# A change to a kernel

A Trainium2 kernel in Tile for eight cores. Each change is traced through the code before it is run; then its result is given, and at the end why.

## The inputs

From the reference program:

~~~python
D_MODEL = 2048
BATCH = 1
SEQ = 256
DEPTH = 1
RET_HEADS = 4
RET_HEAD_DIM = 256
RET_WIDTH = RET_HEADS * RET_HEAD_DIM
RET_CHUNK = 128
RET_ROPE_THETA = 10000.0
MOBA_HEADS = 8
MOBA_HEAD_DIM = 128
MOBA_WIDTH = MOBA_HEADS * MOBA_HEAD_DIM
MOBA_BLOCK = 256
MOBA_TOPK = 3
MOBA_Q_CHUNK = 64
ROPE_THETA = 500000.0
ROT_DIM = MOBA_HEAD_DIM // 4
D_FF = 5632
CONV_WIDTH = 3
EPS = 1e-6
IN_SIZES = (RET_WIDTH, RET_WIDTH, RET_WIDTH, RET_WIDTH,
            MOBA_WIDTH, MOBA_WIDTH, MOBA_WIDTH,
            D_MODEL, D_MODEL)
IN_TOTAL = sum(IN_SIZES)
kernel_name = "hybrid_retention_moba_convffn"
_drawn_inputs = setup_float32
def setup_float32(seed: int = 0) -> dict:
    key = jax.random.key(0)
    ks = jax.random.split(key, 14)
    f32 = jnp.float32
    def normal(k, shape, scale):
        return jax.random.normal(k, shape, f32) * scale
    def gain(k, shape):
        return 1.0 + 0.05 * jax.random.normal(k, shape, f32)
    return {
        "x": jax.random.normal(ks[0], (BATCH, SEQ, D_MODEL), f32),
        "attn_norm_w": gain(ks[1], (DEPTH, D_MODEL)),
        "w_in": normal(ks[2], (DEPTH, D_MODEL, IN_TOTAL), D_MODEL ** -0.5),
        "ret_norm_w": gain(ks[3], (DEPTH, RET_WIDTH)),
        "w_ret_up": normal(ks[4], (DEPTH, RET_WIDTH, D_MODEL), RET_WIDTH ** -0.5),
        "w_moba_up": normal(ks[5], (DEPTH, MOBA_WIDTH, D_MODEL), MOBA_WIDTH ** -0.5),
        "w_out": normal(ks[6], (DEPTH, D_MODEL, D_MODEL), D_MODEL ** -0.5),
        "ffn_norm_w": gain(ks[7], (DEPTH, D_MODEL)),
        "w_ffn_up": normal(ks[8], (DEPTH, D_MODEL, 2 * D_FF), D_MODEL ** -0.5),
        "conv_w": normal(ks[9], (DEPTH, CONV_WIDTH, 2 * D_FF), CONV_WIDTH ** -0.5),
        "conv_b": normal(ks[10], (DEPTH, 2 * D_FF), 0.01),
        "w_ffn_down": normal(ks[11], (DEPTH, D_FF, D_MODEL), D_FF ** -0.5),
        "final_norm_w": gain(ks[12], (D_MODEL,)),
    }
def setup_float32(seed=0):
    import zlib
    import numpy as np
    out = dict(_drawn_inputs(seed))
    spreads = {}
    factors = {'ret_norm_w': 3.491, 'conv_b': 8.0}
    for name, (base, spread) in spreads.items():
        noise = np.random.default_rng([zlib.crc32(name.encode()), seed]).standard_normal(out[name].shape)
        drawn = base * np.exp(spread * noise) if base else spread * noise
        out[name] = __import__('jax').numpy.asarray(drawn.astype(out[name].dtype))
    for name, factor in factors.items():
        out[name] = (out[name] * factor).astype(out[name].dtype)
    return out
def setup_inputs():
    return {k: jnp.asarray(v).astype(jnp.bfloat16) for k, v in setup_float32(0).items()}
~~~

## The kernel

This version passes the check below.

~~~python
import math
from contextlib import ExitStack
import ml_dtypes
import numpy as np
from concourse import bass, mybir
from concourse.libnrt import PhysicalAddress, logical_to_physical_core_id
from concourse.kernels.custom_comms.operand import DstId, remote_transfer
BF = mybir.dt.bfloat16
F32 = mybir.dt.float32
F16 = mybir.dt.float16
ACTF = mybir.ActivationFunctionType
ALU = mybir.AluOpType
AX = mybir.AxisListType
EPS = 1e-6
GROUPS = [list(range(8))]
CORES = ("core_a", "core_b", "hbm")
def input_shard_spec():
    return {
        "w_ret_up": (None, None, CORES),
        "w_moba_up": (None, None, CORES),
        "w_out": (None, None, CORES),
        "w_ffn_down": (None, CORES, None),
        "ret_norm_w": (None, CORES),
        "ffn_norm_w": (None, CORES),
        "final_norm_w": (CORES,),
    }
def _tables():
    pos = np.arange(256, dtype=np.float32)
    f = np.float32(10000.0) ** (-np.arange(0, 256, 2, dtype=np.float32) / np.float32(256))
    ang = (pos[:, None] * f[None, :]).T
    cos, sin = np.cos(ang).astype(np.float32), np.sin(ang).astype(np.float32)
    f2 = np.float32(500000.0) ** (-np.arange(0, 32, 2, dtype=np.float32) / np.float32(32))
    ang2 = (pos[:, None] * f2[None, :]).T
    c2, s2 = np.cos(ang2).astype(np.float32), np.sin(ang2).astype(np.float32)
    rotm = np.concatenate([np.concatenate([c2, c2], 0), np.concatenate([-s2, s2], 0)], 1)
    perm = np.zeros((32, 32), np.float32)
    for m in range(32):
        perm[(m + 16) % 32, m] = 1.0
    i = np.arange(128, dtype=np.float64)
    dec = np.zeros((4, 128, 256), np.float64)
    for h in range(4):
        lg = np.log1p(-np.exp2(-5.0 - h))
        d = i[None, :] - i[:, None]
        diag = np.where(d >= 0, np.exp(lg * np.maximum(d, 0)), 0.0)
        dec[h, :, 0:128] = diag
        dec[h, :, 128:256] = np.exp(lg * (128 + d))
    dec /= 16.0
    tri = np.where(i[None, :] <= i[:, None], 0.0, -1e30)
    return cos, sin, rotm.astype(np.float32), perm, dec.astype(np.float32).reshape(512, 256), tri
def _phys(arm):
    base = arm.logical - arm.logical % 8
    return [logical_to_physical_core_id(base + r, arm.node_id_4 & 1, trn_type="TRN2") for r in range(8)]
def kernel(tc, ins, outs):
    with ExitStack() as es:
        _body(es, tc, ins, outs[0])
def _body(es, tc, ins, out):
    nc = tc.nc
    sb = es.enter_context(tc.sbuf_pool(name="sb", bufs=1))
    big = es.enter_context(tc.sbuf_pool(name="big", bufs=1))
    tmp = es.enter_context(tc.sbuf_pool(name="tmp", bufs=2))
    psp = es.enter_context(tc.psum_pool(name="psp", bufs=8))
    PE, V, S, G, SP = nc.tensor, nc.vector, nc.scalar, nc.gpsimd, nc.sync
    ET = mybir.EngineType
    def T(name, shape, dt=BF):
        return sb.tile(shape, dt, name=name)
    def bank(name, shape, dt=F32):
        return psp.tile(shape, dt, name=name, tag="b")
    def after(inst, target):
        tc.add_manual_dep(inst.ins, target.ins.name, mybir.DependencyInfo(mybir.DependencyClass.Sync, mybir.DependencyReason.DATA))
    cos, sin, rotm, perm, dec, tri = _tables()
    eye = np.eye(128, dtype=np.float32)
    d_idb = nc.inline_tensor(np.concatenate([eye, tri], 1).astype(ml_dtypes.bfloat16), name="c_idb")
    d_rope = nc.inline_tensor((0.25 * np.concatenate([cos, sin], axis=1)).astype(np.float16), name="c_rope")
    d_rotm = nc.inline_tensor(rotm.astype(np.float16), name="c_rotm")
    d_perm = nc.inline_tensor(perm.astype(ml_dtypes.bfloat16), name="c_perm")
    d_dec = nc.inline_tensor((16.0 * dec).astype(np.float16), name="c_dec")
    x = ins["x"][0]
    w_in = ins["w_in"][0].rearrange("(k p) c -> p k c", p=128)
    w_up = ins["w_ffn_up"][0].rearrange("(k p) c -> p k c", p=128)
    Q1 = T("Q1", [128, 2, 256])
    K1 = T("K1", [128, 2, 256])
    VV = T("VV", [128, 2, 2, 128])
    RG = T("RG", [128, 2, 128])
    MQ = T("MQ", [128, 256])
    MK = T("MK", [128, 256])
    ag1r = T("ag1r", [128, 8, 256])
    ag1m = T("ag1m", [128, 8, 256])
    ag2 = [T(f"ag2_{t}", [128, 8, 2, 128]) for t in range(2)]
    ag3 = [T(f"ag3_{t}", [128, 8, 2, 128]) for t in range(2)]
    agss = T("agss", [128, 8, 2], F32)
    ag5s = [T(f"ag5s_{t}", [128, 8, 3], F32) for t in range(2)]
    shared = [Q1, K1, VV, RG, MQ, MK, ag1r, ag1m, *ag2, *ag3, agss, *ag5s]
    cc = es.enter_context(tc.collective(replica_groups=GROUPS, shared_outs=[t[:] for t in shared], sems=20))
    sems = list(cc.sems)
    es.enter_context(tc.manual_schedule(engines={ET.PE, ET.SP, ET.Activation, ET.DVE, ET.Pool}))
    wz = T("wz", [128, 128])
    V.memset(wz[:], 0.0)
    vt = T("vt", [19, 128])
    cvt = T("cvt", [8, 704])
    def warm(n):
        wm = bank("wm", [128, 128])
        for i in range(n):
            PE.matmul(wm[:], wz[:], wz[:], start=True, stop=True)
    warm(34)
    wact = T("wact", [128, 1], F32)
    S.activation(out=wact[:], in_=wz[:, 0:1], func=ACTF.Exp)
    pidv = V.partition_id()
    WIN = 3
    hist = []
    def load(out_, in_, hold=None, win=WIN):
        d = SP.dma_start(out=out_, in_=in_)
        if win and len(hist) >= win:
            after(d, hist[-win])
        if hold is not None:
            after(d, hold)
        hist.append(d)
        return d
    idt = T("idt", [128, 2, 128])
    idb, trib = idt[:, 0, :], idt[:, 1, :]
    SP.dma_start(out=idt[:], in_=d_idb[:, :].rearrange("p (a c) -> p a c", a=2))
    xs = big.tile([128, 2, 2048], BF, name="xs", tag="xs")
    for j in range(4):
        (S, SP, S, SP)[j].dma_start(
            out=xs[:, :, j * 512:(j + 1) * 512],
            in_=x.rearrange("(t p) d -> p t d", p=128)[:, :, j * 512:(j + 1) * 512],
        )
        if j == 1:
            SP.dma_start(out=vt[0:16, :], in_=ins["attn_norm_w"][0].rearrange("(k c) -> k c", c=128))
    pid = SP.partition_id()
    par = pid % 2
    wbig = big.tile([128, 3, 16, 256], BF, name="wbig", tag="wbig")
    w1, w2, w3 = wbig[:, 0], wbig[:, 1], wbig[:, 2]
    off = pid * 128 + par * 896
    def load_w(w, o):
        for j in range(4):
            ks = slice(4 * j, 4 * j + 4)
            load(w[:, ks, :], w_in[:, ks, bass.ds(o, 256)], win=None)
    load_w(w3, off + 4096)
    idf = T("idf", [128, 128], F32)
    V.tensor_copy(out=idf[:], in_=idb)
    rotm_t = T("rotm", [32, 2, 256], F16)
    S.dma_start(out=rotm_t[:], in_=d_rotm[:, :].rearrange("p (a t) -> p a t", a=2))
    prm = T("prm", [32, 32])
    S.dma_start(out=prm[:], in_=d_perm[:, :])
    load_w(w1, off)
    ropeh = T("ropeh", [128, 2, 256], F16)
    SP.dma_start(out=ropeh[:], in_=d_rope[:, :].rearrange("p (a t) -> p a t", a=2))
    load_w(w2, off + 2048)
    dect = T("dect", [128, 256], F16)
    SP.dma_start(out=dect[:], in_=d_dec[bass.ds((pid // 2) * 128, 128), :])
    wmv = T("wmv", [128, 16, 128])
    small = []
    wgr = T("wgr", [128, 16, 256])
    wgm = T("wgm", [128, 16, 256])
    small.append(lambda: SP.dma_start(out=vt[16:17, :], in_=ins["ret_norm_w"][:, :]))
    small.append(lambda: SP.dma_start(out=vt[17:19, :], in_=ins["ffn_norm_w"][0].rearrange("(k c) -> k c", c=128)))
    cw, cb = ins["conv_w"][0], ins["conv_b"]
    ca, cbo = pid * 704, pid * 704 + 5632
    xo = T("xo", [128, 2, 256])
    for s in range(4):
        row = (cw[s:s + 1] if s < 3 else cb)[0].rearrange("(h c) -> h c", h=2)
        small.append(lambda s=s, row=row: SP.dma_start(out=cvt[2 * s:2 * s + 2, :], in_=row[:, bass.ds(ca, 704)]))
    def smalls(n):
        for _ in range(min(n, len(small))):
            small.pop(0)()
    def stream(w, src, n):
        step = w.shape[1] // n
        for j in range(n):
            ks = slice(step * j, step * j + step)
            load(w[:, ks, :], src(ks))
            smalls(1)
    wmu = T("wmu", [128, 8, 256])
    wru = T("wru", [128, 8, 256])
    stream(wmv, lambda ks: w_in[:, ks, bass.ds(pid * 128 + 6144, 128)], 4)
    stream(wgr, lambda ks: w_in[:, ks, bass.ds(pid * 256 + 7168, 256)], 4)
    stream(wgm, lambda ks: w_in[:, ks, bass.ds(pid * 256 + 9216, 256)], 4)
    stream(wmu, lambda ks: ins["w_moba_up"][0].rearrange("(k p) c -> p k c", p=128)[:, ks, :], 2)
    stream(wru, lambda ks: ins["w_ret_up"][0].rearrange("(k p) c -> p k c", p=128)[:, ks, :], 2)
    smalls(99)
    onf = T("onf", [128, 128], F32)
    V.memset(onf[:], 1.0)
    onb = T("onb", [128, 1])
    V.memset(onb[:], 1.0)
    mhalf = T("mhalf", [128, 2], F32)
    V.memset(mhalf[:], -0.5)
    def bcast(dst, src, pattern="R p f -> S p R f", rearrange=False):
        sem = sems.pop(0)
        kw = {"rearrange" if rearrange else "repeat": pattern}
        inc = cc.remote_dma_broadcast_einops(dst, src, remote_sem=sem, **kw)
        trig = cc.last_trigger
        cc.wait_inc(sem, inc, acquire=[dst])
        return trig
    def pair_send(plan, acquire):
        sem = sems.pop(0)
        for arm in tc.SwitchCoreId([mybir.EngineType.Pool], n=128):
            ph = _phys(arm)
            me = arm.logical % 8
            trs, e = [], 0
            for other, dst, src, n in plan(me % 2):
                pa = PhysicalAddress.from_phys(ph[me ^ 1] if other else ph[me])
                trs.append(remote_transfer(
                    dst_ids=[DstId(rid=arm.pa.rid, pnc=pa.pnc)], dma_engine_mask=((1 << n) - 1) << e,
                    remote_sem=sem.sem, src=src, dst=dst))
                e += n
            cc.remote_dma_fused(trs)
        cc.wait_inc(sem, 16, acquire=acquire)
    def rsqrt(dst, ssum, scale, n):
        v = tmp.tile([128, n], F32, name="rsq_v", tag="rsq_v")
        V.tensor_scalar(out=v[:], in0=ssum, scalar1=scale, scalar2=EPS, op0=ALU.mult, op1=ALU.add)
        G.tensor_tensor(out=dst, in0=v[:], in1=mhalf[:, 0:n], op=ALU.pow)
    def diags(col):
        dgs = []
        for t in range(2):
            dg = tmp.tile([128, 128], F32, name="dg", tag="dg")
            V.tensor_scalar(out=dg[:], in0=idf[:], scalar1=col[:, t:t + 1], scalar2=None, op0=ALU.mult)
            dgs.append(dg)
        return dgs
    def bcast_rows(dgs, name):
        ps = bank(name, [128, 256])
        for t in range(2):
            PE.matmul(ps[:, t * 128:(t + 1) * 128], onf[:], dgs[t][:], start=True, stop=True)
        return ps
    pg = bank("pg", [128, 128], BF)
    gn = T("gn", [128, 16], F32)
    xT = big.tile([128, 16, 256], BF, name="xT", tag="xT")
    ss = T("ss", [128, 2, 2], F32)
    q3p = bank("q3p", [128, 2, 256])
    trs = []
    def transposes(j):
        tr = bank("tr", [128, 4, 256], BF)
        trs.append(tr)
        for kk in range(4):
            k = 4 * j + kk
            for t in range(2):
                PE.transpose(tr[:, kk, t * 128:(t + 1) * 128], xs[:, t, k * 128:(k + 1) * 128], idb)
        if j == 0:
            PE.transpose(pg[:, 0:16], vt[0:16, :], idt[0:16, 0, 0:16])
            V.tensor_copy(out=gn[:], in_=pg[:, 0:16])
    def evac(j, n):
        for kk in range(4):
            k = 4 * j + kk
            if kk >= n:
                S.activation(out=xT[:, k, :], in_=trs[j][:, kk, :], func=ACTF.Copy, scale=gn[:, k:k + 1])
            else:
                V.tensor_scalar(out=xT[:, k, :], in0=trs[j][:, kk, :], scalar1=gn[:, k:k + 1], scalar2=None, op0=ALU.mult)
    def squares(h, t):
        junk = tmp.tile([128, 1024], BF, name="junk", tag="junk", bufs=1)
        S.activation(out=junk[:], in_=xs[:, t, h * 1024:(h + 1) * 1024], func=ACTF.Square, accum_out=ss[:, t, h:h + 1])
    def proj_T(ps, w, j):
        for kk in range(4):
            k = 4 * j + kk
            for c in range(2):
                mm = PE.matmul(ps[:, c, :], w[:, k, c * 128:(c + 1) * 128], xT[:, k, :], start=(k == 0 and c == 0), stop=(k == 15 and c == 1))
        return mm
    def proj_N(ps, w, j):
        for kk in range(4):
            k = 4 * j + kk
            for t in range(2):
                PE.matmul(ps[:, t, :], xT[:, k, t * 128:(t + 1) * 128], w[:, k, :], start=(k == 0 and t == 0), stop=(k == 15 and t == 1))
    for j in range(4):
        transposes(j)
    for h in range(2):
        for t in range(2):
            squares(h, t)
    for j in range(4):
        evac(j, 4)
    for j in range(4):
        proj_T(q3p, w3, j)
    sst = T("sst", [128, 2], F32)
    V.tensor_reduce(out=sst[:], in_=ss[:], axis=AX.X, op=ALU.add)
    rstd = T("rstd", [128, 2], F32)
    rsqrt(rstd[:], sst[:], 1.0 / 2048, 2)
    dgs = diags(rstd)
    qs = T("qs", [32, 2, 256])
    S.activation(out=qs[:], in_=q3p[0:32], func=ACTF.Copy)
    q1p = bank("q1p", [128, 2, 256])
    proj_T(q1p, w1, 0)
    t3 = [big.tile([32, 2, 256], F32, name=f"t3{a}", tag=f"f2{a}") for a in "ab"]
    for c in range(2):
        V.tensor_tensor(out=t3[0][:, c, :], in0=q3p[0:32, c, :], in1=rotm_t[:, 0, :], op=ALU.mult)
    rsp = bcast_rows(dgs, "rsp")
    rsb = T("rsb", [128, 256], F32)
    S.activation(out=rsb[:], in_=rsp[:], func=ACTF.Copy)
    psw = bank("psw", [32, 2, 256])
    PE.matmul(psw[:], prm[:], qs[:], start=True, stop=True)
    for c in range(2):
        V.tensor_tensor(out=t3[1][:, c, :], in0=psw[:, c, :], in1=rotm_t[:, 1, :], op=ALU.mult)
    V.tensor_tensor(out=t3[0][:], in0=t3[0][:], in1=t3[1][:], op=ALU.add)
    qk3 = T("qk3", [128, 2, 256])
    for c in range(2):
        V.tensor_tensor(out=qk3[:, c, :], in0=q3p[:, c, :], in1=rsb[:], op=ALU.mult)
    for c in range(2):
        V.tensor_tensor(out=qk3[0:32, c, :], in0=t3[0][:, c, :], in1=rsb[0:32], op=ALU.mult)
    def plan3(p):
        d = MQ if p == 0 else MK
        return [(0, d[:], qk3[:, p], 8), (1, d[:], qk3[:, 1 - p], 8)]
    pair_send(plan3, [MQ[:], MK[:]])
    for j in range(1, 4):
        proj_T(q1p, w1, j)
    rp = big.tile([128, 2, 256], F32, name="rope", tag="rope")
    for a in range(2):
        V.tensor_tensor(out=rp[:, a, :], in0=ropeh[:, a, :], in1=rsb[:], op=ALU.mult)
    qk1 = T("qk1", [128, 2, 256])
    t1 = big.tile([128, 2, 256], F32, name="t1", tag="f2a")
    t2 = big.tile([128, 2, 256], F32, name="t2", tag="f2b")
    for c in range(2):
        V.tensor_tensor(out=t1[:, c, :], in0=q1p[:, c, :], in1=rp[:, 0, :], op=ALU.mult)
        V.tensor_tensor(out=t2[:, c, :], in0=q1p[:, 1 - c, :], in1=rp[:, 1, :], op=ALU.mult)
    V.tensor_tensor(out=qk1[:, 0, :], in0=t1[:, 0, :], in1=t2[:, 0, :], op=ALU.subtract)
    V.tensor_tensor(out=qk1[:, 1, :], in0=t1[:, 1, :], in1=t2[:, 1, :], op=ALU.add)
    V.tensor_copy(out=xo[:], in_=xs[:, :, bass.ds(pidv * 256, 256)])
    def plan1(p):
        d = Q1 if p == 0 else K1
        return [(0, d[:], qk1[:], 8), (1, d[:], qk1[:], 8)]
    pair_send(plan1, [Q1[:], K1[:]])
    w2p = bank("w2p", [128, 2, 256])
    proj_N(w2p, w2, 0)
    proj_N(w2p, w2, 1)
    ms = bank("ms", [128, 384])
    PE.matmul(ms[:, 0:128], MQ[:, 0:128], MK[:, 0:128], start=True, stop=False)
    PE.matmul(ms[:, 128:384], MQ[:, 128:256], MK[:], start=False, stop=False)
    PE.matmul(ms[:, 0:128], idb, trib, start=False, stop=False)
    PE.matmul(ms[:, 256:384], idb, trib, start=False, stop=True)
    mx = T("mx", [128, 2], F32)
    V.reduce_max(out=mx[:, 0:1], in_=ms[:, 0:128], axis=AX.X)
    V.reduce_max(out=mx[:, 1:2], in_=ms[:, 128:384], axis=AX.X)
    sc = 128.0 ** -0.5
    nmx = T("nmx", [128, 2], F32)
    V.tensor_scalar(out=nmx[:], in0=mx[:], scalar1=-sc, scalar2=None, op0=ALU.mult)
    pexp = big.tile([128, 384], F32, name="pexp", tag="f2b")
    sm = T("sm", [128, 2], F32)
    S.activation(out=pexp[:, 0:128], in_=ms[:, 0:128], func=ACTF.Exp, bias=nmx[:, 0:1], scale=sc, accum_out=sm[:, 0:1])
    S.activation(out=pexp[:, 128:384], in_=ms[:, 128:384], func=ACTF.Exp, bias=nmx[:, 1:2], scale=sc, accum_out=sm[:, 1:2])
    rsm = T("rsm", [128, 2], F32)
    V.reciprocal(out=rsm[:], in_=sm[:])
    pb = T("pb", [128, 384])
    V.tensor_scalar(out=pb[:, 0:128], in0=pexp[:, 0:128], scalar1=rsm[:, 0:1], scalar2=None, op0=ALU.mult)
    V.tensor_scalar(out=pb[:, 128:384], in0=pexp[:, 128:384], scalar1=rsm[:, 1:2], scalar2=None, op0=ALU.mult)
    proj_N(w2p, w2, 2)
    proj_N(w2p, w2, 3)
    w2s = T("w2s", [128, 2, 2, 128])
    for t in range(2):
        S.activation(out=w2s[:, :, t, :], in_=w2p[:, t, :].rearrange("p (h c) -> p h c", h=2), func=ACTF.Copy, scale=rstd[:, t:t + 1])
    def plan2(p):
        if p == 0:
            return [(0, VV[:], w2s[:], 8), (1, VV[:, 0], w2s[:, 1], 4), (1, VV[:, 1], w2s[:, 0], 4)]
        return [(0, RG[:], w2s[:, 1], 8), (1, RG[:], w2s[:, 0], 8)]
    pair_send(plan2, [VV[:], RG[:]])
    sp_ = bank("sp_", [128, 384])
    for c in range(2):
        PE.matmul(sp_[:, 0:256], K1[:, c, 0:128], Q1[:, c, :], start=(c == 0), stop=False)
    for c in range(2):
        PE.matmul(sp_[:, 256:384], K1[:, c, 128:256], Q1[:, c, 128:256], start=False, stop=(c == 1))
    sT = T("sT", [128, 384])
    V.tensor_tensor(out=sT[:, 0:256], in0=sp_[:, 0:256], in1=dect[:], op=ALU.mult)
    V.tensor_tensor(out=sT[:, 256:384], in0=sp_[:, 256:384], in1=dect[:, 0:128], op=ALU.mult)
    mvp = bank("mvp", [128, 2, 128])
    for k in range(16):
        for t in range(2):
            PE.matmul(mvp[:, t, :], xT[:, k, t * 128:(t + 1) * 128], wmv[:, k, :], start=(k == 0 and t == 0), stop=(k == 15 and t == 1))
    mv = T("mv", [128, 2, 128])
    for t in range(2):
        S.activation(out=mv[:, t, :], in_=mvp[:, t, :], func=ACTF.Copy, scale=rstd[:, t:t + 1])
    tg = {}
    def gates():
        for name, wt in (("gr", wgr), ("gm", wgm)):
            gp = bank(name + "p", [128, 2, 256])
            for k in range(16):
                for c in range(2):
                    PE.matmul(gp[:, c, :], wt[:, k, c * 128:(c + 1) * 128], xT[:, k, :], start=(k == 0 and c == 0), stop=(k == 15 and c == 1))
                    yield
            gs = T(name + "s", [128, 2, 256])
            for c in range(2):
                V.tensor_tensor(out=gs[:, c, :], in0=gp[:, c, :], in1=rsb[:], op=ALU.mult)
            th = T(name + "t", [128, 2, 256])
            S.activation(out=th[:], in_=gs[:], func=ACTF.Tanh, scale=0.5)
            tg[name] = th
    gen = gates()
    def fill(n):
        for _ in range(n):
            if next(gen, 1) is not None:
                break
    pT = bank("pT", [128, 384], BF)
    for i in range(3):
        PE.transpose(pT[:, i * 128:(i + 1) * 128], pb[:, i * 128:(i + 1) * 128], idb)
    pTs = T("pTs", [128, 384])
    V.tensor_copy(out=pTs[:], in_=pT[:])
    rth = T("rth", [128, 2, 128])
    S.activation(out=rth[:], in_=RG[:], func=ACTF.Tanh, scale=0.5)
    gsl = T("gsl", [128, 2, 128])
    V.scalar_tensor_tensor(out=gsl[:], in0=rth[:], scalar=1.0, in1=RG[:], op0=ALU.add, op1=ALU.mult)
    pv = bank("pv", [128, 32], BF)
    PE.transpose(pv[:, 0:19], vt[:], idt[0:19, 0, 0:19])
    vn = T("vn", [128, 3], F32)
    V.tensor_copy(out=vn[:], in_=pv[:, 16:19])
    rnh = T("rnh", [128, 1], F32)
    V.tensor_scalar(out=rnh[:], in0=vn[:, 0:1], scalar1=0.5, scalar2=None, op0=ALU.mult)
    op_ = bank("op_", [128, 2, 256])
    PE.matmul(op_[:, 0, :], sT[:, 0:128], VV[:, :, 0, :], start=True, stop=False)
    PE.matmul(op_[:, 1, :], sT[:, 128:256], VV[:, :, 0, :], start=False, stop=False)
    PE.matmul(op_[:, 1, :], sT[:, 256:384], VV[:, :, 1, :], start=False, stop=True)
    rss = T("rss", [128, 2], F32)
    for t in range(2):
        junk = tmp.tile([128, 1024], BF, name="junk", tag="junk", bufs=1)
        S.activation(out=junk[:, 0:256], in_=op_[:, t, :], func=ACTF.Square, accum_out=rss[:, t:t + 1])
    rr = T("rr", [128, 2], F32)
    rsqrt(rr[:], rss[:], 1.0 / 256, 2)
    og = T("og", [128, 2, 128])
    for t in range(2):
        V.scalar_tensor_tensor(out=og[:, t, :], in0=op_[:, t, 0:128], scalar=rr[:, t:t + 1], in1=gsl[:, t, :], op0=ALU.mult, op1=ALU.mult)
    om = bank("om", [128, 256])
    PE.matmul(om[:, 0:128], mv[:, 0, :], pTs[:, 0:128], start=True, stop=False)
    PE.matmul(om[:, 128:256], mv[:, 0, :], pTs[:, 128:256], start=False, stop=False)
    PE.matmul(om[:, 128:256], mv[:, 1, :], pTs[:, 256:384], start=False, stop=True)
    paym = T("paym", [128, 256])
    S.activation(out=paym[:], in_=om[:], func=ACTF.Copy)
    bcast(ag1m[:], paym[:])
    fill(12)
    cvp = bank("cvp", [128, 64], BF)
    for i in range(5):
        PE.transpose(cvp[:, 8 * i:8 * i + 8], cvt[:, i * 128:(i + 1) * 128], idt[0:8, 0, 0:8])
    PE.transpose(cvp[0:64, 40:48], cvt[:, 640:704], idt[0:8, 0, 0:8])
    PE.transpose(cvp[:, 48:56], cvt[:, 576:704], idt[0:8, 0, 0:8])
    vc = T("vc", [128, 11, 4], F32)
    cvv = cvp[:, 0:56].rearrange("p (i s h) -> p i s h", s=4, h=2)
    for h in range(2):
        half = 0.5 if h == 0 else 1.0
        V.tensor_scalar(out=vc[:, 5 * h:5 * h + 5, :], in0=cvv[:, 0:5, :, h], scalar1=half, scalar2=None, op0=ALU.mult)
        V.tensor_scalar(out=vc[64 * h:64 * h + 64, 10, :], in0=cvv[64 * h:64 * h + 64, 5 + h, :, h], scalar1=half, scalar2=None, op0=ALU.mult)
    xop = bank("xop", [128, 2, 256], BF)
    for c in range(2):
        for t in range(2):
            PE.transpose(xop[:, c, t * 128:(t + 1) * 128], xo[:, t, c * 128:(c + 1) * 128], idb)
    xoT = T("xoT", [128, 2, 256])
    S.activation(out=xoT[:], in_=xop[:], func=ACTF.Copy)
    xoW = T("xoW", [128, 2, 256])
    hfw = T("hfw", [128, 2], F32)
    V.tensor_scalar(out=hfw[:], in0=vn[:, 1:3], scalar1=0.5, scalar2=None, op0=ALU.mult)
    for c in range(2):
        V.tensor_scalar(out=xoW[:, c, :], in0=xop[:, c, :], scalar1=vn[:, 1 + c:2 + c], scalar2=None, op0=ALU.mult)
    fill(14)
    ogp = bank("ogp", [128, 256], BF)
    for t in range(2):
        PE.transpose(ogp[:, t * 128:(t + 1) * 128], og[:, t, :], idb)
    payr = T("payr", [128, 256])
    V.tensor_scalar(out=payr[:], in0=ogp[:], scalar1=rnh[:], scalar2=None, op0=ALU.mult)
    g1r = bcast(ag1r[:], payr[:])
    fill(99)
    wo = T("wo", [128, 16, 256])
    wu = T("wu", [128, 16, 1472])
    for j in range(2):
        ks = slice(8 * j, 8 * j + 8)
        load(wo[:, ks, :], ins["w_out"][0].rearrange("(k p) c -> p k c", p=128)[:, ks, :], hold=g1r)
    def load_u(c0, c1, n, holds):
        holds = list(holds)
        for h, o in ((0, ca), (1, cbo)):
            for j in range(n):
                ks = slice(16 // n * j, 16 // n * (j + 1))
                load(wu[:, ks, 768 * h + c0:768 * h + c1], w_up[:, ks, bass.ds(o + c0, c1 - c0)], hold=holds.pop(0) if holds else None)
    mg = [T(f"mg{t}", [128, 2, 128]) for t in range(2)]
    h2 = []
    def up_mm(name, w, src, tk):
        ps = [bank(name, [128, 128]) for _ in range(2)]
        for c in range(2):
            for k in range(8):
                PE.matmul(ps[c][:], w[:, k, c * 128:(c + 1) * 128], src[:, k, tk], start=(k == 0), stop=(k == 7))
        return ps
    for t in range(2):
        tk = slice(t * 128, (t + 1) * 128)
        um = up_mm("um", wmu, ag1m, tk)
        a2 = tmp.tile([128, 2, 128], F32, name="a2", tag="a2")
        for c in range(2):
            V.scalar_tensor_tensor(out=a2[:, c, :], in0=tg["gm"][:, c, tk], scalar=1.0, in1=um[c][:], op0=ALU.add, op1=ALU.mult)
        ur = up_mm("ur", wru, ag1r, tk)
        a1 = tmp.tile([128, 2, 128], F32, name="a1", tag="a1")
        for c in range(2):
            V.scalar_tensor_tensor(out=a1[:, c, :], in0=tg["gr"][:, c, tk], scalar=1.0, in1=ur[c][:], op0=ALU.add, op1=ALU.mult)
            last = V.tensor_tensor(out=mg[t][:, c, :], in0=a1[:, c, :], in1=a2[:, c, :], op=ALU.add)
        h2.append(last)
        bcast(ag2[t][:], mg[t][:], "R p c f -> S p R c f")
    warm(12)
    x1 = [T(f"x1_{t}", [128, 2, 128], F32) for t in range(2)]
    x1w = [T(f"x1w{t}", [128, 2, 128]) for t in range(2)]
    ssx = T("ssx", [128, 2], F32)
    sxp = bank("sxp", [128, 2])
    h3 = []
    sqs = []
    for t in range(2):
        tk = slice(t * 128, (t + 1) * 128)
        yo = [bank("yo", [128, 128]) for _ in range(2)]
        for c in range(2):
            for k in range(16):
                PE.matmul(yo[c][:], wo[:, k, c * 128:(c + 1) * 128], ag2[t][:, k // 2, k % 2, :], start=(k == 0), stop=(k == 15))
            last = V.scalar_tensor_tensor(out=x1w[t][:, c, :], in0=yo[c][:], scalar=hfw[:, c:c + 1], in1=xoW[:, c, tk], op0=ALU.mult, op1=ALU.add)
        h3.append(last)
        for c in range(2):
            V.scalar_tensor_tensor(out=x1[t][:, c, :], in0=yo[c][:], scalar=0.5, in1=xoT[:, c, tk], op0=ALU.mult, op1=ALU.add)
        bcast(ag3[t][:], x1w[t][:], "R p c f -> S p R c f")
        sq = tmp.tile([128, 2, 128], BF, name="sq", tag="sq")
        S.activation(out=sq[:], in_=x1[t][:], func=ACTF.Square)
        sqs.append(sq)
    for t in range(2):
        for c in range(2):
            PE.matmul(sxp[:, t:t + 1], sqs[t][:, c, :], onb[:], start=(t == 0 and c == 0), stop=(t == 1 and c == 1))
    hs = V.tensor_copy(out=ssx[:], in_=sxp[:])
    g3s = bcast(agss[:], ssx[:])
    load_u(0, 256, 4, [h2[0], h2[1], h2[1], h3[0], hs])
    load_u(256, 704, 4, [])
    wd = big.tile([128, 6, 2048], BF, name="wd", tag="wbig")
    wdn = ins["w_ffn_down"][0]
    for k in range(5):
        load(wd[:, k, :], wdn[k * 128:(k + 1) * 128, :])
    load(wd[0:64, 5, :], wdn[640:704, :])
    fwb = T("fwb", [128, 256])
    SP.dma_start(out=fwb[:], in_=ins["final_norm_w"][:].partition_broadcast(128))
    s3 = T("s3", [128, 2], F32)
    r3 = T("r3", [128, 2], F32)
    r3b = T("r3b", [128, 256], F32)
    def norm3():
        V.tensor_reduce(out=s3[:], in_=agss[:].rearrange("p r t -> p t r"), axis=AX.X, op=ALU.add)
        rsqrt(r3[:], s3[:], 1.0 / 2048, 2)
        r3p = bcast_rows(diags(r3), "r3p")
        V.tensor_copy(out=r3b[:], in_=r3p[:])
    act = T("act", [128, 6, 256])
    G.memset(act[64:128, 5, :], 0.0)
    G.memset(wd[64:128, 5, :], 0.0)
    def ffn_mm(lhs, up, t):
        for k in range(16):
            PE.matmul(up[:, t * 128:(t + 1) * 128], lhs(k), ag3[t][:, k // 2, k % 2, :], start=(k == 0), stop=(k == 15))
    post = []
    done = set()
    def finish(i):
        if i >= 0 and i not in done:
            done.add(i)
            post[i][2]()
    def ffn_post(up, idx, kind, k, late):
        u = tmp.tile([128, 258], BF, name="u", tag="u", bufs=3)
        cv = lambda s: vc[:, idx, s:s + 1]
        y = tmp.tile([128, 256], F32, name="y", tag="y", bufs=3)
        V.memset(u[:, 0:2], 0.0)
        if post:
            post[-1][0]()
        if late:
            finish(len(post) - 2)
            post[-1][1]()
            if post[-1][3] == "b":
                finish(len(post) - 1)
        V.tensor_tensor(out=u[:, 2:258], in0=up[:], in1=r3b[:], op=ALU.mult)
        S.activation(out=y[:], in_=u[:, 2:258], func=ACTF.Identity, bias=cv(3), scale=cv(2))
        if post and not late:
            post[-1][1]()
            finish(len(post) - 2)
        st = {}
        def tap1():
            V.scalar_tensor_tensor(out=y[:], in0=u[:, 1:257], scalar=cv(1), in1=y[:], op0=ALU.mult, op1=ALU.add)
        def tap0():
            o = y
            if kind != "a":
                o = st["z"] = tmp.tile([128, 256], BF, name="z", tag="z", bufs=2)
            n = 64 if kind == "t" else 0
            if kind != "b":
                V.scalar_tensor_tensor(out=y[0:n or 128], in0=u[0:n or 128, 0:256], scalar=cv(0)[0:n or 128], in1=y[0:n or 128], op0=ALU.mult, op1=ALU.add)
                th = st["th"] = tmp.tile([128, 256], F32, name="th", tag="th", bufs=2)
                S.activation(out=th[0:n or 128], in_=y[0:n or 128], func=ACTF.Tanh)
            if kind != "a":
                V.scalar_tensor_tensor(out=o[n:128], in0=u[n:128, 0:256], scalar=cv(0)[n:128], in1=y[n:128], op0=ALU.mult, op1=ALU.add)
        def fin_():
            n = 64 if kind == "t" else 128
            if kind != "b":
                g = gs_[k] = tmp.tile([128, 256], BF, name="g", tag="g", bufs=5)
                V.scalar_tensor_tensor(out=g[0:n], in0=st["th"][0:n], scalar=1.0, in1=y[0:n], op0=ALU.add, op1=ALU.mult)
            if kind != "a":
                V.tensor_tensor(out=act[0:n, k, :], in0=gs_[k][0:n], in1=st["z"][128 - n:128], op=ALU.mult)
        post.append((tap1, tap0, fin_, kind))
    def flush():
        finish(len(post) - 2)
        post[-1][0]()
        post[-1][1]()
        finish(len(post) - 1)
    def lhs_of(i, h):
        return lambda k: wu[:, k, 768 * h + i * 128:768 * h + (i + 1) * 128]
    gs_ = {}
    first = [bank("up", [128, 256]) for _ in range(4)]
    def first_mm(h, ts):
        for t_ in ts:
            for k0 in range(0, 16, 4):
                for i in range(2):
                    for t in t_:
                        for k in range(k0, k0 + 4):
                            PE.matmul(first[2 * h + i][:, t * 128:(t + 1) * 128], lhs_of(i, h)(k), ag3[t][:, k // 2, k % 2, :],
                                      start=(k == 0 and t == 0), stop=(k == 15 and t == 1))
    first_mm(0, ((0,), (1,)))
    norm3()
    G.tensor_copy(out=wu[:, :, 704:768], in_=wu[:, :, 1408:1472])
    for i in range(2):
        ffn_post(first[i], i, "a", i, False)
    first_mm(1, ((0, 1),))
    for i in range(2):
        ffn_post(first[2 + i], 5 + i, "b", i, False)
    mid = [bank("up", [128, 256]) for _ in range(3)]
    for k0 in range(0, 16, 4):
        for j in range(3):
            for t in range(2):
                for k in range(k0, k0 + 4):
                    PE.matmul(mid[j][:, t * 128:(t + 1) * 128], lhs_of(2 + j, 0)(k), ag3[t][:, k // 2, k % 2, :],
                              start=(k == 0 and t == 0), stop=(k == 15 and t == 1))
    for j in range(3):
        ffn_post(mid[j], 2 + j, "a", 2 + j, False)
    for kind, i in (("b", 2), ("b", 3), ("t", 5), ("b", 4)):
        up = bank("up", [128, 256])
        for t in range(2):
            ffn_mm(lhs_of(i, kind == "b"), up, t)
        ffn_post(up, 10 if kind == "t" else 5 + i, kind, i, True)
    flush()
    P = (((0, 256),), ((0, 192), (192, 64)))
    sndb = big.tile([128, 2, 2048], BF, name="sndb", tag="xs")
    otb = big.tile([128, 2, 8, 256], BF, name="otb", tag="xT")
    fin = T("fin", [128, 2], F32)
    fs = T("fs", [128, 2, 3], F32)
    V.memset(fs[:], 0.0)
    V.memset(fs[:, :, 2:3], 256 * EPS)
    x2w = big.tile([128, 2, 256], BF, name="x2w", tag="rope")
    wdv = wd[:].rearrange("p k (s f) -> p k s f", s=8)
    KO = (0, 1, 2, 3, 5, 4)
    def part(buf, o, w):
        return buf[:, 8 * o:8 * o + 8 * w].rearrange("p (s f) -> p s f", s=8)
    rs4 = [[part(ag2[t][:].rearrange("p r c f -> p (r c f)"), o, w) for o, w in P[t]] for t in range(2)]
    ag5 = (ag1r, ag1m)
    def down(t, u):
        tk = slice(t * 128, (t + 1) * 128)
        o, w = P[t][u]
        n = 4 if w == 64 else 2
        grp = [(s0, bank("dp", [128, n, w])) for s0 in range(0, 8, n)]
        for ks in (KO[:4], KO[4:]):
            for i, (s0, dp) in enumerate(grp):
                for k in ks:
                    PE.matmul(dp[:], act[:, k, tk], wdv[:, k, s0:s0 + n, o:o + w], start=(k == 0), stop=(k == KO[-1]))
                if len(ks) == 4 and i == 1:
                    yield 0
        dst = part(sndb[:, t], o, w)
        for i, (s0, dp) in enumerate(grp):
            if i % 2 == 0:
                V.tensor_copy(out=dst[:, s0:s0 + n], in_=dp[:])
            else:
                S.activation(out=dst[:, s0:s0 + n], in_=dp[:], func=ACTF.Copy)
        bcast(rs4[t][u], dst, "R p S f -> S p R f", rearrange=True)
    def gather(t, u):
        o, w = P[t][u]
        x2 = bank("x2", [128, w])
        for c in range(2):
            lo, hi = max(o, c * 128), min(o + w, c * 128 + 128)
            if lo < hi:
                PE.matmul(x2[:, lo - o:hi - o], x1[t][:, c, :], idf[:, lo - c * 128:hi - c * 128], start=(lo == o), stop=False)
        for r in range(8):
            PE.matmul(x2[:], idb, rs4[t][u][:, r, :], start=False, stop=(r == 7))
        junk = tmp.tile([128, 1024], BF, name="junk", tag="junk", bufs=1)
        src = x2w[:, t, o:o + w]
        last = o + w == 256
        def square():
            S.activation(out=junk[:, 0:w], in_=x2[:], func=ACTF.Square, accum_out=fs[:, t, u:u + 1])
        if last:
            square()
        mul = V.scalar_tensor_tensor(out=src, in0=x2[:], scalar=2048.0 ** 0.5, in1=fwb[:, o:o + w], op0=ALU.mult, op1=ALU.mult)
        if last:
            bcast(ag5s[t][:], fs[:, t, :])
        else:
            square()
        bcast(ag5[t][:, :, o:o + w], src)
        return mul
    def scale(t):
        fsum = T(f"fsum{t}", [128, 1], F32)
        V.tensor_reduce(out=fsum[:], in_=ag5s[t][:].rearrange("p r o -> p (r o)"), axis=AX.X, op=ALU.add)
        G.tensor_tensor(out=fin[:, t:t + 1], in0=fsum[:], in1=mhalf[:, 0:1], op=ALU.pow)
    def store(t):
        f = fin[:, t:t + 1]
        S.activation(out=otb[:, t, 0:2], in_=ag5[t][:, 0:2], func=ACTF.Copy, scale=f)
        V.tensor_scalar(out=otb[:, t, 2:8], in0=ag5[t][:, 2:8], scalar1=f, scalar2=None, op0=ALU.mult)
    def write(t, hold=None):
        d = SP.dma_start(out=out[0, t * 128:(t + 1) * 128, :], in_=otb[:, t].rearrange("p s f -> p (s f)"))
        if hold is not None:
            after(d, hold)
    for _ in down(0, 0):
        pass
    d10 = down(1, 0)
    next(d10)
    gather(0, 0)
    scale(0)
    for _ in d10:
        pass
    for _ in down(1, 1):
        pass
    store(0)
    gather(1, 0)
    x5 = gather(1, 1)
    write(0, x5)
    scale(1)
    store(1)
    write(1)
~~~

## The check

Each version is built for the chip and then run in the instruction-level simulator with its race detector on. The run must end, and the outputs must be finite and agree with the reference within bounds. A version can fail by a data race, a semaphore race, a deadlock, NaN or inf, wrong values, a read of memory that it has not written, or a refusal by the build. The simulator fills memory that was never written with NaN and refuses most reads of bytes that still belong to an earlier tile. Tile gives a tile its slot at its first write; tiles of one tag take their slots in the order in which the code first writes them, while other ready work may be reordered; a deadlock over slots is found when the kernel is built.

## Change 1, to the kernel above

~~~diff
--- before.py
+++ after.py
@@ -364,17 +364,15 @@
     tg = {}
     def gates():
         for name, wt in (("gr", wgr), ("gm", wgm)):
-            gp = bank(name + "p", [128, 2, 256])
-            for k in range(16):
-                for c in range(2):
-                    PE.matmul(gp[:, c, :], wt[:, k, c * 128:(c + 1) * 128], xT[:, k, :], start=(k == 0 and c == 0), stop=(k == 15 and c == 1))
+            gs = T(name + "s", [128, 2, 256])
+            th = tg[name] = T(name + "t", [128, 2, 256])
+            for c in range(2):
+                gp = bank(name + "p", [128, 256])
+                for k in range(16):
+                    PE.matmul(gp[:], wt[:, k, c * 128:(c + 1) * 128], xT[:, k, :], start=(k == 0), stop=(k == 15))
                     yield
-            gs = T(name + "s", [128, 2, 256])
-            for c in range(2):
-                V.tensor_tensor(out=gs[:, c, :], in0=gp[:, c, :], in1=rsb[:], op=ALU.mult)
-            th = T(name + "t", [128, 2, 256])
-            S.activation(out=th[:], in_=gs[:], func=ACTF.Tanh, scale=0.5)
-            tg[name] = th
+                V.tensor_tensor(out=gs[:, c, :], in0=gp[:], in1=rsb[:], op=ALU.mult)
+                S.activation(out=th[:, c, :], in_=gs[:, c, :], func=ACTF.Tanh, scale=0.5)
     gen = gates()
     def fill(n):
         for _ in range(n):
@@ -451,12 +449,11 @@
     for j in range(2):
         ks = slice(8 * j, 8 * j + 8)
         load(wo[:, ks, :], ins["w_out"][0].rearrange("(k p) c -> p k c", p=128)[:, ks, :], hold=g1r)
-    def load_u(c0, c1, n, holds):
-        holds = list(holds)
-        for h, o in ((0, ca), (1, cbo)):
-            for j in range(n):
-                ks = slice(16 // n * j, 16 // n * (j + 1))
-                load(wu[:, ks, 768 * h + c0:768 * h + c1], w_up[:, ks, bass.ds(o + c0, c1 - c0)], hold=holds.pop(0) if holds else None)
+    def load_u(h, c0, c1, holds):
+        o = (ca, cbo)[h]
+        for j in range(4):
+            ks = slice(4 * j, 4 * j + 4)
+            load(wu[:, ks, 768 * h + c0:768 * h + c1], w_up[:, ks, bass.ds(o + c0, c1 - c0)], hold=holds[j] if j < len(holds) else None)
     mg = [T(f"mg{t}", [128, 2, 128]) for t in range(2)]
     h2 = []
     def up_mm(name, w, src, tk):
@@ -475,6 +472,7 @@
         a1 = tmp.tile([128, 2, 128], F32, name="a1", tag="a1")
         for c in range(2):
             V.scalar_tensor_tensor(out=a1[:, c, :], in0=tg["gr"][:, c, tk], scalar=1.0, in1=ur[c][:], op0=ALU.add, op1=ALU.mult)
+        for c in range(2):
             last = V.tensor_tensor(out=mg[t][:, c, :], in0=a1[:, c, :], in1=a2[:, c, :], op=ALU.add)
         h2.append(last)
         bcast(ag2[t][:], mg[t][:], "R p c f -> S p R c f")
@@ -499,20 +497,6 @@
         sq = tmp.tile([128, 2, 128], BF, name="sq", tag="sq")
         S.activation(out=sq[:], in_=x1[t][:], func=ACTF.Square)
         sqs.append(sq)
-    for t in range(2):
-        for c in range(2):
-            PE.matmul(sxp[:, t:t + 1], sqs[t][:, c, :], onb[:], start=(t == 0 and c == 0), stop=(t == 1 and c == 1))
-    hs = V.tensor_copy(out=ssx[:], in_=sxp[:])
-    g3s = bcast(agss[:], ssx[:])
-    load_u(0, 256, 4, [h2[0], h2[1], h2[1], h3[0], hs])
-    load_u(256, 704, 4, [])
-    wd = big.tile([128, 6, 2048], BF, name="wd", tag="wbig")
-    wdn = ins["w_ffn_down"][0]
-    for k in range(5):
-        load(wd[:, k, :], wdn[k * 128:(k + 1) * 128, :])
-    load(wd[0:64, 5, :], wdn[640:704, :])
-    fwb = T("fwb", [128, 256])
-    SP.dma_start(out=fwb[:], in_=ins["final_norm_w"][:].partition_broadcast(128))
     s3 = T("s3", [128, 2], F32)
     r3 = T("r3", [128, 2], F32)
     r3b = T("r3b", [128, 256], F32)
@@ -522,8 +506,6 @@
         r3p = bcast_rows(diags(r3), "r3p")
         V.tensor_copy(out=r3b[:], in_=r3p[:])
     act = T("act", [128, 6, 256])
-    G.memset(act[64:128, 5, :], 0.0)
-    G.memset(wd[64:128, 5, :], 0.0)
     def ffn_mm(lhs, up, t):
         for k in range(16):
             PE.matmul(up[:, t * 128:(t + 1) * 128], lhs(k), ag3[t][:, k // 2, k % 2, :], start=(k == 0), stop=(k == 15))
@@ -570,7 +552,7 @@
                 g = gs_[k] = tmp.tile([128, 256], BF, name="g", tag="g", bufs=5)
                 V.scalar_tensor_tensor(out=g[0:n], in0=st["th"][0:n], scalar=1.0, in1=y[0:n], op0=ALU.add, op1=ALU.mult)
             if kind != "a":
-                V.tensor_tensor(out=act[0:n, k, :], in0=gs_[k][0:n], in1=st["z"][128 - n:128], op=ALU.mult)
+                (G if k < 2 else V).tensor_tensor(out=act[0:n, k, :], in0=gs_[k][0:n], in1=st["z"][128 - n:128], op=ALU.mult)
         post.append((tap1, tap0, fin_, kind))
     def flush():
         finish(len(post) - 2)
@@ -581,7 +563,15 @@
         return lambda k: wu[:, k, 768 * h + i * 128:768 * h + (i + 1) * 128]
     gs_ = {}
     first = [bank("up", [128, 256]) for _ in range(4)]
+    def row_sums():
+        for t in range(2):
+            for c in range(2):
+                PE.matmul(sxp[:, t:t + 1], sqs[t][:, c, :], onb[:], start=(t == 0 and c == 0), stop=(t == 1 and c == 1))
+        hs = V.tensor_copy(out=ssx[:], in_=sxp[:])
+        bcast(agss[:], ssx[:])
+        return hs
     def first_mm(h, ts):
+        r = None
         for t_ in ts:
             for k0 in range(0, 16, 4):
                 for i in range(2):
@@ -589,7 +579,23 @@
                         for k in range(k0, k0 + 4):
                             PE.matmul(first[2 * h + i][:, t * 128:(t + 1) * 128], lhs_of(i, h)(k), ag3[t][:, k // 2, k % 2, :],
                                       start=(k == 0 and t == 0), stop=(k == 15 and t == 1))
-    first_mm(0, ((0,), (1,)))
+                if h == 0 and t_ == (0,) and k0 == 0:
+                    r = row_sums()
+        return r
+    load_u(0, 0, 256, [h2[0], h2[1], h2[1], h3[0]])
+    hs = first_mm(0, ((0,), (1,)))
+    load_u(1, 0, 256, [hs])
+    for h in range(2):
+        load_u(h, 256, 704, [])
+    wd = big.tile([128, 6, 2048], BF, name="wd", tag="wbig")
+    wdn = ins["w_ffn_down"][0]
+    for k in range(5):
+        load(wd[:, k, :], wdn[k * 128:(k + 1) * 128, :])
+    load(wd[0:64, 5, :], wdn[640:704, :])
+    fwb = T("fwb", [128, 256])
+    SP.dma_start(out=fwb[:], in_=ins["final_norm_w"][:].partition_broadcast(128))
+    G.memset(act[64:128, 5, :], 0.0)
+    G.memset(wd[64:128, 5, :], 0.0)
     norm3()
     G.tensor_copy(out=wu[:, :, 704:768], in_=wu[:, :, 1408:1472])
     for i in range(2):
@@ -597,20 +603,23 @@
     first_mm(1, ((0, 1),))
     for i in range(2):
         ffn_post(first[2 + i], 5 + i, "b", i, False)
-    mid = [bank("up", [128, 256]) for _ in range(3)]
-    for k0 in range(0, 16, 4):
-        for j in range(3):
-            for t in range(2):
-                for k in range(k0, k0 + 4):
-                    PE.matmul(mid[j][:, t * 128:(t + 1) * 128], lhs_of(2 + j, 0)(k), ag3[t][:, k // 2, k % 2, :],
-                              start=(k == 0 and t == 0), stop=(k == 15 and t == 1))
-    for j in range(3):
-        ffn_post(mid[j], 2 + j, "a", 2 + j, False)
-    for kind, i in (("b", 2), ("b", 3), ("t", 5), ("b", 4)):
+    def chunked(tiles, h):
+        ps = [bank("up", [128, 256]) for _ in tiles]
+        for k0 in range(0, 16, 4):
+            for j, i in enumerate(tiles):
+                for t in range(2):
+                    for k in range(k0, k0 + 4):
+                        PE.matmul(ps[j][:, t * 128:(t + 1) * 128], lhs_of(i, h)(k), ag3[t][:, k // 2, k % 2, :],
+                                  start=(k == 0 and t == 0), stop=(k == 15 and t == 1))
+        for j, i in enumerate(tiles):
+            ffn_post(ps[j], 5 * h + i, "ab"[h], i, False)
+    chunked((2, 3, 4), 0)
+    chunked((2, 3), 1)
+    for kind, i in (("t", 5), ("b", 4)):
         up = bank("up", [128, 256])
         for t in range(2):
             ffn_mm(lhs_of(i, kind == "b"), up, t)
-        ffn_post(up, 10 if kind == "t" else 5 + i, kind, i, True)
+        ffn_post(up, 10 if kind == "t" else 5 + i, kind, i, False)
     flush()
     P = (((0, 256),), ((0, 192), (192, 64)))
     sndb = big.tile([128, 2, 2048], BF, name="sndb", tag="xs")
@@ -631,12 +640,13 @@
         o, w = P[t][u]
         n = 4 if w == 64 else 2
         grp = [(s0, bank("dp", [128, n, w])) for s0 in range(0, 8, n)]
-        for ks in (KO[:4], KO[4:]):
+        for ks in (KO[:3], KO[3:]):
             for i, (s0, dp) in enumerate(grp):
                 for k in ks:
                     PE.matmul(dp[:], act[:, k, tk], wdv[:, k, s0:s0 + n, o:o + w], start=(k == 0), stop=(k == KO[-1]))
-                if len(ks) == 4 and i == 1:
+                if ks == KO[:3] and i in (1, 3):
                     yield 0
+        yield 1
         dst = part(sndb[:, t], o, w)
         for i, (s0, dp) in enumerate(grp):
             if i % 2 == 0:
@@ -679,15 +689,17 @@
         d = SP.dma_start(out=out[0, t * 128:(t + 1) * 128, :], in_=otb[:, t].rearrange("p s f -> p (s f)"))
         if hold is not None:
             after(d, hold)
-    for _ in down(0, 0):
+    da, db, dc = down(0, 0), down(1, 0), down(1, 1)
+    next(da)
+    next(da)
+    next(db)
+    for _ in da:
         pass
-    d10 = down(1, 0)
-    next(d10)
+    for _ in db:
+        pass
     gather(0, 0)
     scale(0)
-    for _ in d10:
-        pass
-    for _ in down(1, 1):
+    for _ in dc:
         pass
     store(0)
     gather(1, 0)
~~~

### Trace

1. Hunks in order.
 - `gates`: one bank `gp` of [128, 256] per half `c`, evacuated per half. `gs` and `th` keep their shapes, and `tg[name]` is set early.
 - `load_u` takes `h`; n is fixed at 4.
 - `mg`: the two adds move to a loop of their own.
 - The `sxp` sums, the `agss` broadcast and the loads of `wu`, `wd` and `fwb` move behind the `first` tiles. The row sums run inside `first_mm`.
 - `G.memset` of `act` and `wd` moves.
 - The `act` product goes to `G` for k < 2.
 - `chunked` replaces `mid`; tiles b2 and b3 join it, and `late` is always False.
 - `down` splits `KO` 3 and 3 with more yields. The tail interleaves `da`, `db` and `dc`.

2. Gates. Per name there are 2 × 16 yields, so 64 in all, as before. `fill(12)` issues c=0, k=0..11. `fill(14)` issues k=12..15, then the `V.tensor_tensor` and Tanh of half 0, then a new `gp` with k=0..9 of half 1. `fill(99)` runs the remaining 38 and the final evacuation, until `next(gen, 1)` returns 1. Can `tg["gm"]` be read before it is filled? It is read in the `um` loop, after `fill(99)`, and both halves of `th` are written by then. Each bank has its own `start=(k == 0)`, so no group clears another's bits. One `gp` is open at a time beside `cvp`, `xop` or `ogp`; eight banks hold that.

3. `load_u` holds. Old list: h=0 gets h2[0], h2[1], h2[1], h3[0], and the first chunk of h=1 gets `hs`. New: `load_u(0, 0, 256, [h2[0], h2[1], h2[1], h3[0]])` and `load_u(1, 0, 256, [hs])`. These are the same holds in the same order. Column slices are 0:256, 768:1024, 256:704 and 1024:1472, as before. In the `mg` hunk both halves of `a1` and `a2` are written before the adds, and `last` is still c=1.

4. Can the moved row sums close a cycle? `first_mm(0, ...)` on PE starts with t=0, k=0..3 for i=0, 1; it needs `ag3[0]` and the first h=0 chunk of `wu`. Those loads stand earlier on SP and none of them waits for `hs`. Then PE runs the four `sxp` matmuls, which need `sqs` from ScalarE, whose inputs come from `yo`. `hs` follows on `V`, and only then is the h=1 load released. PE reads only h=0 columns until `first_mm(1, ...)`, coded after that load. Across cores, a core's `agss` now waits for all peers' `ag3[0]`, whose sends precede any need for `agss`. The dependency runs one way.

5. PSUM there. First writes come in the order first[0], first[1], `sxp`, `r3p`, first[2], first[3]. The earlier `yo` banks are read by `x1w` and `x1`, coded before. `sxp` sits in its own bank; t=0, c=0 starts, and column 1 finds its bit clear and is overwritten, which matches the per quadrant and column `has_written` rule in the Trainium skill's PSUM page. In first[i], t=0 runs completely, then t=1 without `start` on other columns.

6. Moved reads. `wd` is first written by its loads before the `down` matmuls. `wd[64:128, 5, :]` and `act[64:128, 5, :]` are zeroed by `G` ahead of `norm3`. `fwb` is loaded before `gather`. The old `wbig` reads by PE are long coded. `agss` is read in `norm3`, after the broadcast's `wait_inc(..., acquire=[dst])`. `g3s` had no other reader.

7. The Pool product. `gs_[k]`, `st["z"]` and `act` are bf16 in SBUF; for kind "b" n=128, so the slices are 0:128, and no PSUM operand goes to Pool. Could Pool stall everything? It first runs `G.tensor_copy(out=wu[:, :, 704:768] ...)`, which waits for the h=1 loads of 1024:1472. Those loads wait only for earlier loads and `hs`. So fin of b0 and b1 comes late at worst, and the z slots they hold come free.

8. Post pipeline with `late` False. Posts: 0 a0, 1 a1, 2 b0, 3 b1, 4 a2, 5 a3, 6 a4, 7 b2, 8 b3, 9 t5, 10 b4. `ffn_post` n calls tap1(n-1), the `u` and `y` writes, tap0(n-1), fin(n-2).
 - `u`, 3 slots: u_n needs tap0(n-3), done in call n-2.
 - `y`, 3 slots: y_n needs fin(n-3), done in call n-1.
 - `z` and `th`, 2 slots: tap0(n-1) writes while only those of n-2 may still be live; fin(n-3) is earlier.
 - `g`, 5 slots: the sixth, at fin(9), takes g_0's slot, last read at fin(2).
 `flush` runs fin(9), taps of 10, fin(10). Each b follows its a: b4 is fin(10), a4 fin(6). Index `5 * h + i` gives 7 and 8 for b2 and b3, equal to the old 5 + i. The t5 product keeps `V`, with inputs starting at 0 and 64 as in the old line. The Vector page warns of a hang for such pairs; Tile makes the affected later instructions wait, and this is outside any critical section.

9. `chunked` takes 3, then 2 banks; each set's reads are coded before the next writes, so PE in program order never waits for a later reader.

10. `down`. `da` with w=256, n=2 takes four banks of 2 × 256 fp32 = 2 KiB. Two `next(da)` calls run k 0, 1, 2 on all four. `next(db)` opens two banks of 2 × 192: six live. Finishing `da` runs k 3, 5, 4 and stops at 4; it then passes `yield 1`, copies and broadcasts. `db` then opens its other two, four live. `dc` has w=64, n=4, two banks, beside `x2`. The peak is six of eight. Bits: `start=(k == 0)` once per bank, which one group owns.

11. Remote writes. `db` now broadcasts into peers' `ag2[1]` before this core's `gather(0, 0)`. Can a peer still be reading `ag2[1]` in `yo`? The send rests on `r3b`, hence on every peer's `agss`, which follows its `yo` matmuls through `x1`, `sqs`, `sxp` and `ssx`. That closes it. `ag5` reuses `ag1r` and `ag1m`, whose readers precede the same point. Semaphores popped: 3 pair sends, 2, 2, 2, 1, 3 for `down`, 5 for `gather`: 18 of 20, each used once.

12. Tail order. `scale(0)` waits on VectorE for `ag5s[0]` before `dc`'s copies. Peers send theirs after `da`'s parts only, so nothing circles back to `dc`. `gather(1, 0)` follows `db`'s broadcast.

13. Weighing: no fault was found. The riskiest new access is `db`'s earlier remote write into `ag2[1]`, closed by `bcast(agss[:], ssx[:])` with its wait before `norm3`. Next is the load held on `hs`, closed by h=0 loads standing earlier. The remote-DMA helper's inner wait placement is not printed. The forecast is a pass.

Verdict before the run: it passes the check (chance of passing: 88 in 100).

### Result

The version passed the check.

## Why change 1 passed

A near version read memory that it had not written, or went out of bounds:

~~~text
concourse.bass_interp.WorkerFailure: Worker process crashed during simulation: 1 (exit code 1), 2 (exit code 1), 4 (exit code 1), 5 (exit code 1), 6 (exit code 1), 7 (exit code 1)
Worker 1 raised RuntimeError: Attempt to read data for sbuf tensor wu_1054 (id: 94) accessed memory that's uninitialized
(The other workers' errors are in this exception's `raised`, and on stderr.)
~~~

From that version to this one:

~~~diff
--- before.py
+++ after.py
@@ -450,10 +450,9 @@
         ks = slice(8 * j, 8 * j + 8)
         load(wo[:, ks, :], ins["w_out"][0].rearrange("(k p) c -> p k c", p=128)[:, ks, :], hold=g1r)
-    def load_u(c0, c1, n, holds):
-        holds = list(holds)
-        for h, o in ((0, ca), (1, cbo)):
-            for j in range(n):
-                ks = slice(16 // n * j, 16 // n * (j + 1))
-                load(wu[:, ks, 768 * h + c0:768 * h + c1], w_up[:, ks, bass.ds(o + c0, c1 - c0)], hold=holds.pop(0) if holds else None)
+    def load_u(h, c0, c1, holds):
+        o = (ca, cbo)[h]
+        for j in range(4):
+            ks = slice(4 * j, 4 * j + 4)
+            load(wu[:, ks, 768 * h + c0:768 * h + c1], w_up[:, ks, bass.ds(o + c0, c1 - c0)], hold=holds[j] if j < len(holds) else None)
     mg = [T(f"mg{t}", [128, 2, 128]) for t in range(2)]
     h2 = []
@@ -584,7 +583,9 @@
                     r = row_sums()
         return r
+    load_u(0, 0, 256, [h2[0], h2[1], h2[1], h3[0]])
     hs = first_mm(0, ((0,), (1,)))
-    load_u(0, 256, 4, [h2[0], h2[1], h2[1], h3[0], hs])
-    load_u(256, 704, 4, [])
+    load_u(1, 0, 256, [hs])
+    for h in range(2):
+        load_u(h, 256, 704, [])
     wd = big.tile([128, 6, 2048], BF, name="wd", tag="wbig")
     wdn = ins["w_ffn_down"][0]
~~~

The change moves the first up-projection matmuls and the weight loads relative to each other, so the easiest break was `wu` being read before it was filled. `load_u(0, 0, 256, [h2[0], h2[1], h2[1], h3[0]])` stands before `hs = first_mm(0, ((0,), (1,)))`, whose matmuls read `wu` columns 0:256 through `lhs_of(i, 0)`. The h=1 half is loaded after `hs` exists, but before `first_mm(1, ((0, 1),))`.

The rule comes from Tile's dependency tracking: a read waits only for writes traced before it. A load coded later is ordered after the read instead.

The near version ran `first_mm(0, ...)` first and loaded both halves afterwards, because its `load_u` issued h=0 and h=1 in one call whose fifth hold, `hs`, comes out of `first_mm`. Its message, uninitialized memory in `wu_1054`, names that buffer. The only reads of `wu` coded ahead of its loads in that version are the PE matmuls of `first_mm(0, ...)`. Splitting `load_u` by `h` lets the half with no `hs` hold go first and leaves the `hs` hold on the half not yet needed. In the earlier passing kernel both `load_u` calls stood before `first_mm(0, ...)`, and `hs` was made earlier still.

On a chip. No chip run of this version is shown, and a pass in the simulator leaves that open.

The trace in hindsight. The forecast was right. Step 4 decided it: h=0 loads stand earlier, and h=1 is read only after its load. It framed this as a cycle question, and step 6, on moved reads, leaves out `wu`.

Step 5 is false in "In first[i], t=0 runs completely": that holds for first[0] and first[1]. `first_mm(1, ((0, 1),))` alternates t=0 and t=1 every four k; the single `start` per bank still stands.

Step 8 is false in "tap1(n-1), the u and y writes": `V.memset(u[:, 0:2], 0.0)` writes u before tap1. The slot count is unharmed.

Step 12 is false in "after da's parts only": each peer's `gather(0, 0)` is coded after `db` is exhausted too. `dc` stays outside that chain.

The pass settles step 13's doubt about the unprinted helper for the simulator.

To carry over. When matmuls are moved ahead of weight loads in a Tile kernel, check for each column range read that its load is coded before the read, and that the load's hold does not come out of that same read.
